# Prologue reordering: second-half v and z weights in the recycled q/k weight slots, earlier first-job weight splits, reordered q/k splits and gate-row work

A Trainium2 kernel in raw Bass, reviewed for correctness before it was run.

## The reference

~~~python
import jax, jax.numpy as jnp
from jax import lax
import numpy as np
D_MODEL = 1024
BATCH = 1
SEQ = 1024
DEPTH = 1
SB_HEADS = 8
SB_HEAD_DIM = 64
SB_WIDTH = SB_HEADS * SB_HEAD_DIM
Q_BLOCK = 128
ML_HEADS = 4
ML_HEAD_DIM = 128
ML_WIDTH = ML_HEADS * ML_HEAD_DIM
ML_CHUNK = 64
CONV_WIDTH = 4
N_BRANCH = 2
SPLIT_SIZES = (SB_WIDTH, SB_WIDTH, SB_WIDTH, SB_WIDTH,
               ML_WIDTH, ML_WIDTH, ML_WIDTH, ML_WIDTH, ML_WIDTH,
               ML_HEADS, ML_HEADS, D_MODEL, D_MODEL)
IN_COLS = 4 * SB_WIDTH + 5 * ML_WIDTH + 2 * ML_HEADS + N_BRANCH * D_MODEL
F_GATE_OFFSET = 4 * SB_WIDTH + 5 * ML_WIDTH + ML_HEADS
DEEPNORM_ALPHA = (2.0 * DEPTH) ** 0.25
DEEPNORM_BETA = (8.0 * DEPTH) ** -0.25
LN_EPS = 1e-5
kernel_name = "hybrid_stickbreak_mlstm_deepnorm_adaln"
def layer_norm(x, g, b):
    xf = x.astype(jnp.float32)
    mu = xf.mean(-1, keepdims=True)
    var = jnp.mean(jnp.square(xf - mu), -1, keepdims=True)
    return ((xf - mu) * lax.rsqrt(var + LN_EPS) * g + b).astype(x.dtype)
def causal_depthwise_conv(x, w, b):
    C = x.shape[-1]
    y = lax.conv_general_dilated(
        x, w[:, None, :].astype(x.dtype), window_strides=(1,),
        padding=[(CONV_WIDTH - 1, 0)], dimension_numbers=('NWC', 'WIO', 'NWC'),
        feature_group_count=C)
    return y + b
def to_heads(a, n_heads):
    B, S, W = a.shape
    return a.reshape(B, S, n_heads, W // n_heads).transpose(0, 2, 1, 3)
def from_heads(a):
    B, H, S, d = a.shape
    return a.transpose(0, 2, 1, 3).reshape(B, S, H * d)
def stick_breaking_attention(q, k, v):
    B, H, S, d = q.shape
    scale = d ** -0.5
    outs = []
    for blk in range(S // Q_BLOCK):
        q0 = blk * Q_BLOCK
        kend = q0 + Q_BLOCK
        qb = q[:, :, q0:kend]
        kb = k[:, :, :kend]
        vb = v[:, :, :kend]
        z = jnp.einsum('bhtd,bhsd->bhts', qb, kb).astype(jnp.float32) * scale
        t_idx = q0 + jnp.arange(Q_BLOCK)[:, None]
        s_idx = jnp.arange(kend)[None, :]
        causal = s_idx < t_idx
        log_beta = jax.nn.log_sigmoid(z)
        log_rem = jnp.where(causal, jax.nn.log_sigmoid(-z), 0.0)
        suffix = lax.cumsum(log_rem, axis=3, reverse=True) - log_rem
        attn = jnp.where(causal, jnp.exp(log_beta + suffix), 0.0)
        outs.append(jnp.einsum('bhts,bhsd->bhtd', attn.astype(vb.dtype), vb))
    return jnp.concatenate(outs, axis=2)
def mlstm_chunkwise(q, k, v, i_pre, log_f):
    B, H, S, dk = q.shape
    dv = v.shape[-1]
    L = ML_CHUNK
    NC = S // L
    q = q.astype(jnp.float32) * dk ** -0.5
    k = k.astype(jnp.float32)
    v = v.astype(jnp.float32)
    def to_chunks(a):
        return jnp.moveaxis(a.reshape(B, H, NC, L, *a.shape[3:]), 2, 0)
    xs = (to_chunks(q), to_chunks(k), to_chunks(v), to_chunks(i_pre), to_chunks(log_f))
    causal = jnp.tril(jnp.ones((L, L), dtype=bool))
    def step(carry, xs_c):
        C, n, m = carry
        qb, kb, vb, ib, fb = xs_c
        b = jnp.cumsum(fb, axis=-1)
        b_last = b[..., -1]
        D = jnp.where(causal, b[..., :, None] - b[..., None, :] + ib[..., None, :], -jnp.inf)
        inter = b + m[..., None]
        m_t = jnp.maximum(inter, D.max(-1))
        w_inter = jnp.exp(inter - m_t)
        s_mat = jnp.exp(D - m_t[..., None]) * jnp.einsum('bhtd,bhsd->bhts', qb, kb)
        num = (w_inter[..., None] * jnp.einsum('bhtd,bhde->bhte', qb, C)
               + jnp.einsum('bhts,bhse->bhte', s_mat, vb))
        den = w_inter * jnp.einsum('bhtd,bhd->bht', qb, n) + s_mat.sum(-1)
        h = num / jnp.maximum(jnp.abs(den), jnp.exp(-m_t))[..., None]
        g = b_last[..., None] - b + ib
        m_new = jnp.maximum(b_last + m, g.max(-1))
        decay = jnp.exp(b_last + m - m_new)
        wk = jnp.exp(g - m_new[..., None])
        C_new = decay[..., None, None] * C + jnp.einsum('bhs,bhsd,bhse->bhde', wk, kb, vb)
        n_new = decay[..., None] * n + jnp.einsum('bhs,bhsd->bhd', wk, kb)
        return (C_new, n_new, m_new), h
    init = (jnp.zeros((B, H, dk, dv), jnp.float32),
            jnp.zeros((B, H, dk), jnp.float32),
            jnp.zeros((B, H), jnp.float32))
    _, hs = lax.scan(step, init, xs)
    return jnp.moveaxis(hs, 0, 2).reshape(B, H, S, dv)
def head_norm(h, g):
    mu = h.mean(-1, keepdims=True)
    var = jnp.mean(jnp.square(h - mu), -1, keepdims=True)
    return from_heads((h - mu) * lax.rsqrt(var + LN_EPS)) * g
def hybrid_layer(x, c, w_ada, b_ada, w_in, b_in, conv_w, conv_b, ml_norm_g,
                 w_sb_proj, w_ml_proj, w_out, ln_g, ln_b):
    dtype = x.dtype
    mod = jax.nn.silu(c) @ w_ada + b_ada
    shift, scale, gate = jnp.split(mod, 3, axis=-1)
    h = x * (1.0 + scale[:, None, :]) + shift[:, None, :]
    proj = h @ w_in + b_in
    points = []
    acc = 0
    for size in SPLIT_SIZES[:-1]:
        acc += size
        points.append(acc)
    (sb_q, sb_k, sb_v, sb_z, ml_q, ml_k, ml_v, ml_o, ml_z,
     ml_i, ml_f, g_sb, g_ml) = jnp.split(proj, points, axis=-1)
    y_sb = stick_breaking_attention(to_heads(sb_q, SB_HEADS), to_heads(sb_k, SB_HEADS),
                                    to_heads(sb_v, SB_HEADS))
    y_sb = (from_heads(y_sb) * jax.nn.silu(sb_z)) @ w_sb_proj
    qk = jax.nn.silu(causal_depthwise_conv(jnp.concatenate([ml_q, ml_k], -1), conv_w, conv_b))
    mq, mk = jnp.split(qk, 2, axis=-1)
    i_pre = ml_i.astype(jnp.float32).transpose(0, 2, 1)
    log_f = jax.nn.log_sigmoid(ml_f.astype(jnp.float32)).transpose(0, 2, 1)
    hm = mlstm_chunkwise(to_heads(mq, ML_HEADS), to_heads(mk, ML_HEADS),
                         to_heads(ml_v, ML_HEADS), i_pre, log_f)
    hm = head_norm(hm, ml_norm_g).astype(dtype)
    y_ml = (hm * jax.nn.sigmoid(ml_o) * jax.nn.silu(ml_z)) @ w_ml_proj
    y = (jax.nn.sigmoid(g_sb) * y_sb + jax.nn.sigmoid(g_ml) * y_ml) @ w_out
    return layer_norm(DEEPNORM_ALPHA * x + (1.0 + gate[:, None, :]) * y, ln_g, ln_b)
def setup_inputs(seed: int = 0) -> dict:
    key = jax.random.key(seed)
    ks = jax.random.split(key, 14)
    D = D_MODEL
    nrm = lambda k, shape: jax.random.normal(k, shape, jnp.float32)
    x = nrm(ks[0], (BATCH, SEQ, D))
    c = nrm(ks[1], (BATCH, D))
    w_ada = nrm(ks[2], (DEPTH, D, 3 * D)) * (0.1 * D ** -0.5)
    b_ada = 0.01 * nrm(ks[3], (DEPTH, 3 * D))
    w_in = nrm(ks[4], (DEPTH, D, IN_COLS)) * D ** -0.5
    b_in = 0.02 * nrm(ks[5], (DEPTH, IN_COLS))
    b_in = b_in.at[:, F_GATE_OFFSET:F_GATE_OFFSET + ML_HEADS].add(
        jnp.linspace(3.0, 6.0, ML_HEADS, dtype=jnp.float32))
    conv_w = nrm(ks[6], (DEPTH, CONV_WIDTH, 2 * ML_WIDTH)) * CONV_WIDTH ** -0.5
    conv_b = 0.02 * nrm(ks[7], (DEPTH, 2 * ML_WIDTH))
    ml_norm_g = 1.0 + 0.02 * nrm(ks[8], (DEPTH, ML_WIDTH))
    w_sb_proj = nrm(ks[9], (DEPTH, SB_WIDTH, D)) * (SB_WIDTH ** -0.5 * DEEPNORM_BETA)
    w_ml_proj = nrm(ks[10], (DEPTH, ML_WIDTH, D)) * (ML_WIDTH ** -0.5 * DEEPNORM_BETA)
    w_out = nrm(ks[11], (DEPTH, D, D)) * (D ** -0.5 * DEEPNORM_BETA)
    ln_g = 1.0 + 0.02 * nrm(ks[12], (DEPTH, D))
    ln_b = 0.02 * nrm(ks[13], (DEPTH, D))
    return {"x": x, "c": c, "w_ada": w_ada, "b_ada": b_ada, "w_in": w_in, "b_in": b_in,
            "conv_w": conv_w, "conv_b": conv_b, "ml_norm_g": ml_norm_g,
            "w_sb_proj": w_sb_proj, "w_ml_proj": w_ml_proj, "w_out": w_out,
            "ln_g": ln_g, "ln_b": ln_b}
def reference(x, c, w_ada, b_ada, w_in, b_in, conv_w, conv_b, ml_norm_g,
              w_sb_proj, w_ml_proj, w_out, ln_g, ln_b):
    for l in range(DEPTH):
        x = hybrid_layer(x, c, w_ada[l], b_ada[l], w_in[l], b_in[l], conv_w[l], conv_b[l],
                         ml_norm_g[l], w_sb_proj[l], w_ml_proj[l], w_out[l], ln_g[l], ln_b[l])
    return x
_drawn_inputs = setup_inputs
def setup_inputs(seed=0):
    import zlib
    import numpy as np
    out = dict(_drawn_inputs(seed))
    spreads = {}
    factors = {'b_ada': 8.0, 'conv_b': 8.0, 'ml_norm_g': 8.0, 'ln_g': 2.89, 'ln_b': 2.747}
    for name, (base, spread) in spreads.items():
        noise = np.random.default_rng([zlib.crc32(name.encode()), seed]).standard_normal(out[name].shape)
        drawn = base * np.exp(spread * noise) if base else spread * noise
        out[name] = __import__('jax').numpy.asarray(drawn.astype(out[name].dtype))
    for name, factor in factors.items():
        out[name] = (out[name] * factor).astype(out[name].dtype)
    return out
~~~

## The kernel before

This version passed the check below.

Parts that the change does not touch are left out, as marked.

~~~python
from contextlib import ExitStack
import concourse.bass as bass
from concourse import mybir
ALU = mybir.AluOpType
ACT = mybir.ActivationFunctionType
F32 = mybir.dt.float32
F32R = mybir.dt.float32r
P = 128
D = 1024
S = 1024
KT = D // P
HALF = 512
W_SB = 512
W_ML = 512
NH = W_ML // P
NC = S // P
SB_SCALE = 64 ** -0.5
ML_SCALE = 128 ** -0.5
ALPHA = 2.0 ** 0.25
EPS = 1e-5
SOFT_CAP = 30.0
EXP_CAP = 2.0 ** 62
BARRED = -1.0e4
OFF_SB = [0, W_SB, 2 * W_SB, 3 * W_SB]
OFF_ML = [4 * W_SB + n * W_ML for n in range(5)]
OFF_IF = 4 * W_SB + 5 * W_ML
OFF_GSB = OFF_IF + 2 * NH
OFF_GML = OFF_GSB + D
ROW_B = 0
ROW_GSB = 36
ROW_GML = 44
ROW_CW = 52
ROW_CB = 84
ROW_NG = 92
ROW_ADA = 96
ROW_C = 120
JOB_MM = 3 * KT * 2
PRO_JOBS = 5
JOBS = ["mlk", "mlq", "mlv", "mlo", "mlz", "sbq", "sbk", "sbv", "sbz"]
JOBS_LAST = JOBS[:5] + ["gml0", "gsb0", "gsb1", "gsb2"]
NJ = len(JOBS)
GATE_0 = 3
J_GATES = PRO_JOBS + NH * NJ
J_MERGE = J_GATES + KT - GATE_0
J_OUT = J_MERGE + 3 * KT - 1
C_GATES, C_MERGE = 2 * J_GATES, 2 * J_MERGE
# ... lines 47 to 52 left out
SLOTS = [[(3, 0, 512, 0)],
# ... lines 54 to 57 left out
NS = len(SLOTS)
LOWER_DONE = 6
# ... lines 60 to 69 left out
NCAP = caps(NS)
NSCAN = scans(NS)
HALF_0 = 8
PRE = 48
PRO = [("if", 0), ("v", 0), ("z", 0), ("if", 1), ("q", 0), ("k", 0), ("q", 1), ("k", 1), ("v", 1), ("z", 1)]
PRO_NAMES = ["if", "q", "k", "v", "z"]
KH = KT // 2
A_BUFS = 4
BLOCKS = [[0], [1], [2, 3], [4, 5], [6, 7]]
BLOCK_OF = [b for b, tiles in enumerate(BLOCKS) for _ in tiles]
Y_BUFS = 4
def pro_slot(g):
    return g - PRO.index(("q", 0))
def ada_pieces(b):
    if b < 2:
        return [(b, 0, KT)]
    return [(2 * b - 2 + part, part * KT // 2, (part + 1) * KT // 2) for part in range(2)]
def ada_freed(number):
    return [KT * b + hi for b in range(len(BLOCKS)) for n, _, hi in ada_pieces(b) if n == number - A_BUFS][0]
# ... lines 89 to 129 left out
def build_kernel(nc, x, c, w_ada, b_ada, w_in, b_in, conv_w, conv_b, ml_norm_g, w_sb_proj, w_ml_proj, w_out,
                 ln_g, ln_b, out):
    ysb_dram = nc.dram_tensor("ysb_scratch", (NH, P, S), F32, kind="Internal").ap()
    bm_dram = nc.dram_tensor("bm_scratch", (NH, S), F32, kind="Internal").ap()
    yml_dram = nc.dram_tensor("yml_scratch", (NH, P, S), F32, kind="Internal").ap()
# ... lines 135 to 142 left out
    with ExitStack() as ctx:
        def sb(name, shape, dt=F32, to=None):
            return (to or ctx).enter_context(nc.sbuf_tensor(name, shape, dt))
        def sem(name):
            return ctx.enter_context(nc.semaphore(name))
        bank = [ctx.enter_context(nc.psum_tensor(f"bank{n}", [P, HALF], F32)) for n in range(8)]
# ... lines 149 to 250 left out
        ada_summed = sem("ada_summed")
        rows_i_in, if_used, if_moved = sem("rows_i_in"), sem("if_used"), sem("if_moved")
        ada_used, ada_done, mod_done = sem("ada_used"), sem("ada_done"), sem("mod_done")
        h_full, hH_done, hL_done = sem("h_full"), sem("hH_done"), sem("hL_done")
        rows_zero, rows_in, f_ln = sem("rows_zero"), sem("rows_in"), sem("f_ln")
        part_filled, part_drained, b_scanned = sem("part_filled"), sem("part_drained"), sem("b_scanned")
        q_rows, q_exp, tok_done = sem("q_rows"), sem("q_exp"), sem("tok_done")
        wH_done, wL_done = sem("wH_done"), sem("wL_done")
        w_first_used = sem("w_first_used")
        filled = [sem(f"proj_filled{h}") for h in range(2)]
        drained = [sem(f"proj_drained{h}") for h in range(2)]
        m_filled = [sem(f"misc_filled{n}") for n in range(2)]
        m_drained = [sem(f"misc_drained{n}") for n in range(2)]
# ... lines 264 to 294 left out
        M_PRO, M_PER = [10, 9], [20, 20]
# ... lines 296 to 302 left out
        F_V, F_MK, F_MV, F_CHUNK, F_HN = 0, 1, 2, 3, 19
# ... lines 304 to 328 left out
        GROUP = {"sbq": 0, "sbk": 1, "sbv": 2, "sbz": 3, "mlq": 4, "mlk": 5, "mlv": 6, "mlo": 7, "mlz": 8}
        H_NEXT, H_TAP, H_CB, H_NG, H_NEG = 9, {"q": 18, "k": 22}, {"q": 26, "k": 27}, 28, 32
# ... lines 331 to 334 left out
        def _(sp):
            sp.dma_start(prm[ROW_C:ROW_C + KT, :], c[0].rearrange("(t p) -> t p", p=P)).then_inc(c_in, 16)
            sp.dma_start(prm[ROW_ADA:ROW_ADA + 3 * KT, :], b_ada[0].rearrange("(t p) -> t p", p=P)).then_inc(c_in, 16)
            def load(slot, src, split):
                if split is not None:
                    sp.wait_ge(wL_done, split)
                sp.dma_start(w_raw[:, slot, :, 0:src.shape[2]], src).then_inc(w_in_s[slot], 16)
            def pro_load(g):
                name, q = PRO[g]
                off, width = ([(OFF_IF, 2 * NH)] + [(o, P) for o in OFF_SB])[PRO_NAMES.index(name)]
                load(g % 3, w_in_v[:, 4 * q:4 * q + 4, off:off + width], g - 2 if g >= 3 else None)
            for b, tiles in enumerate(BLOCKS):
                cols_b = slice(tiles[0] * P, (tiles[-1] + 1) * P)
                for number, lo, hi in ada_pieces(b):
                    if number >= A_BUFS:
                        sp.wait_ge(ada_used, ada_freed(number))
                    for what in range(2):
                        sp.dma_start(ada_piece(number, lo, hi)[:, :, what], w_ada_w[:, lo:hi, what, cols_b])\
                            .then_inc(a_in[number % A_BUFS], 16)
                sp.dma_start(x_rows[:, :, cols_b], x_v[:, :, cols_b]).then_inc(x_cols_in[b], 16)
                for g in {0: range(3), 3: range(3, 6), 4: range(6, 2 * PRO_JOBS)}.get(b, ()):
                    pro_load(g)
            sp.wait_ge(rows_zero, 5)
            sp.wait_ge(drained[1], 1)
            sp.wait_ge(if_moved, 3)
            for q in range(4):
                sp.dma_start(r_f[32 * q:32 * q + NH, :], r_if[NH:2 * NH, :]).then_inc(rows_in, 16)
            off = dict(zip(("mlq", "mlk", "mlv", "mlo", "mlz"), OFF_ML)) |\
                dict(zip(("sbq", "sbk", "sbv", "sbz"), [o + P for o in OFF_SB]))
            def iteration(i, last):
                for j, name in enumerate(JOBS_LAST if last else JOBS):
                    start = i * P + off[name] if name in off else \
                        {"gsb": OFF_GSB, "gml": OFF_GML}[name[:3]] + int(name[3]) * P
                    for q in range(2):
                        slot, split = (2 * PRO_JOBS + 2 * j + q) % 3, chunk(i, 2 * j + q) - 2
                        load(slot, w_in_v[:, 4 * q:4 * q + 4, bass.ds(start, P)], split)
            for i in range(NH):
                iteration(i, i == NH - 1)
            for m in range(GATE_0, KT):
                for q in range(2):
                    g = C_GATES + 2 * (m - GATE_0) + q
                    load(g % 3, w_in_v[:, 4 * q:4 * q + 4, OFF_GSB + m * P:OFF_GSB + (m + 1) * P], g - 2)
            def merge_loads(m, u, first):
# ... lines 378 to 389 left out
            for n in range(2 * KT):
                if n < 4:
                    sp.wait_ge(g_acc_step, KT)
                elif n < 7:
                    sp.wait_ge(wL_done, merge_chunk(KT - 1, n - 3) + 1)
                else:
                    sp.wait_ge(woL_done, n - 6)
                sp.dma_start(wo_buffer[n % 7], w_out_v[:, n // 2, halves(n % 2)]).then_inc(wo_in[n % 7], 16)
            sp.wait_ge(filled[1], J_OUT)
            sp.dma_start(gate1[:], b_ada[0:1, 2 * D:3 * D].broadcast_to((P, D))).then_inc(bc_in, 16)
            sp.dma_start(lng[:], ln_g[0:1, :].broadcast_to((P, D))).then_inc(bc_in, 16)
            sp.dma_start(lnb[:], ln_b[0:1, :].broadcast_to((P, D))).then_inc(bc_in, 16)
            for q in range(2):
                sp.dma_start(x_in[:, q:q + 1], x_v[:, q:q + 1]).then_inc(x_tile_in[q], 16)
            for n in range(NC - 1):
                sp.wait_ge(out_done, n + 1)
                sp.dma_start(out_v[:, n], res[:, n % 2]).then_inc(stored[n % 2], 16)
                if n + 2 < NC:
                    sp.dma_start(x_in[:, n % 2], x_v[:, n + 2]).then_inc(x_tile_in[n % 2], 16)
            for half in range(2):
                sp.wait_ge(out_done, NC + half)
                sp.dma_start(out_v[:, NC - 1, halves(half)], res[:, 1, halves(half)]).then_inc(stored[1], 16)
            sp.wait_ge(stored[0], 16 * (NC // 2))
            sp.wait_ge(stored[1], 16 * (NC // 2 + 1))
        @block.gpsimd
        def _(pool):
# ... lines 416 to 436 left out
            for z in (r_i, r_f, r_if):
                g.memset(z[:], 0.0).then_inc(rows_zero, 1)
            g.memset(r_one[:], 1.0).then_inc(rows_zero, 1)
            pool.wait_ge(rows_zero, 4)
            g.memset(r_one[:, 0:S:P], 0.0).then_inc(rows_zero, 1)
            pool.wait_ge(drained[1], 1)
            pool.wait_ge(if_moved, 3)
            for q in range(4):
                pool.dma_start(r_i[32 * q:32 * q + NH, :], r_if[0:NH, :]).then_inc(rows_i_in, 16)
            pool.wait_ge(bm_made, 1)
            pool.dma_start(bm_dram[:, :], bm[0:NH, :]).then_inc(bm_out, 16)
# ... lines 448 to 477 left out
        def _(pe):
            t = nc.tensor
            def split_product(ps, lhs, rhs, k, kt, done=None):
                (aH, aL), (bH, bL) = lhs, rhs
                t.matmul(ps, aH, bH, start=k == 0, stop=False)
                t.matmul(ps, aH, bL, start=False, stop=False)
                return t.matmul(ps, aL, bH, start=False, stop=k == kt - 1)
            def project(i, lo, hi, base_job=None, other_banks=0):
                for n in range(lo, hi):
                    j, r = divmod(n, JOB_MM)
# ... lines 488 to 502 left out
                    if r == JOB_MM // 2 - 1:
                        ins.then_inc(filled[half], 1)
                    elif half == 1 and r == 11:
                        ins.then_inc(w_first_used, 1)
# ... lines 507 to 533 left out
            def gate_rows(d):
                for n in range(2):
                    pe.wait_ge(m_drained[n], d + 3 - n)
                if d % 4 == 0:
                    pe.wait_ge(wL_done, PRO.index(("if", d // 4)) + 1)
                for odd in range(2):
                    for half in range(2):
                        ins = t.matmul(pro_ps[0][2 * odd + half], w_if[:, d + odd], h_raw[:, odd, halves(half)],
                                       start=d == 0, stop=d == KT - 2, skip_group_check=True)
                        if d == KT - 2 and odd:
                            ins.then_inc(filled[half], 1)
                if d < KT - 2:
                    ins.then_inc(if_used, 1)
            def pro_weights(name, q):
                g = PRO.index((name, q))
                pe.wait_ge(wL_done, g + 1)
                return [z[:, pro_slot(g)] for z in (w_proH, w_proL)] if name in "qk" else [z[:, g % 3] for z in (wH, wL)]
            def pro_product(name, half, k, first, kt):
                w = [z[:, k % KH] for z in pro_weights(name, k // KH)]
                return split_product(pro_banks[name][half][:], w, (hH[:, k, halves(half)], hL[:, k, halves(half)]),
                                     k - first, kt)
            def early(k, names):
                pe.wait_ge(hL_done, k + 1)
                for name in names:
                    for half in range(2):
                        ins = pro_product(name, half, k, 0, KH)
                        if k == KH - 1:
                            ins.then_inc(part_filled, 1)
            def lower(name, half):
                pe.wait_ge(part_drained, 2 * "qk".index(name) + half + 1)
                for k in range(KH):
                    pro_product(name, half, k, 0, KT)
            def tile_of(k, name):
                pe.wait_ge(hL_done, k + 1)
                for half in range(2):
                    ins = pro_product(name, half, k, 0, KT)
                    if k == KT - 1:
                        ins.then_inc(filled[half], 1)
            def late(name):
                for half in range(2):
                    pe.wait_ge(drained[half], PRO_NAMES.index({"v": "q", "z": "k"}[name]) + 1)
                    for k in range(KH, KT):
                        ins = pro_product(name, half, k, KH, KH)
                    ins.then_inc(filled[half], 1)
            def gate_columns():
                pe.wait_ge(q_exp, 3)
                pe.wait_ge(tok_done, 2)
                for n in range(2):
                    pe.wait_ge(m_drained[n], M_PRO[n] - 1)
                    for q in range(4):
                        cc = 4 * n + q
                        ins = t.transpose(misc_ps[n][:, q * P:(q + 1) * P], r_q[:, cc * P:(cc + 1) * P], ident[:])
                    ins.then_inc(m_filled[n], 1)
# ... lines 587 to 600 left out
            turn_x(3)
            early(2, "vz")
            gate_rows(2)
            ada_columns(3)
            turn_x(4)
            early(3, "vz")
            turn_x(5)
            lower("q", 0)
            lower("q", 1)
            lower("k", 0)
            gate_rows(4)
            ada_columns(4)
            turn_x(6)
            lower("k", 1)
# ... lines 615 to 630 left out
            def scores(i, s):
                for n, (tb, lo, hi, off) in enumerate(SLOTS[s]):
                    tt, kk = slice(tb * P, (tb + 1) * P), slice(lo, hi)
                    for h in range(2):
                        r = slice(64 * h, 64 * h + 64)
                        if n == 0:
# ... lines 637 to 640 left out
                            elif h == 0:
                                pe.wait_ge(pair_split, i * 4 + 4)
                            if i == 0 and s == 0:
                                pe.wait_ge(drained[h], PRO_JOBS)
# ... lines 645 to 748 left out
            def merge_tile(m, u, first):
                for r in range(1 if first else 0, 3):
                    kt = NH if r else KT
                    for half in range(2):
                        pe.wait_ge(drained[half], merge_job(m, r) - 1)
                        for k in range(kt):
# ... lines 755 to 763 left out
                            if r == 0 and half == 1 and k == 3:
                                ins.then_inc(w_first_used, 1)
                        ins.then_inc(filled[half], 1)
            merge_tile(0, 0, True)
            for g in range((KT - 2) // 3):
# ... lines 769 to 771 left out
            def out_product(n, half, k):
                y = [z[n % Y_BUFS][:, k] for z in (yH, yL)]
                ins = split_product(out_ps[n % 3][half][:], y, (hH[:, k, halves(half)], hL[:, k, halves(half)]), k, KT)
                if k == KT - 1:
                    ins.then_inc(filled[half], 1)
            def last_quarters():
                n = NC - 1
                for q in range(2):
                    cols_q = slice(HALF + q * HALF // 2, HALF + (q + 1) * HALF // 2)
                    for k in range(KT):
                        y = [z[n % Y_BUFS][:, k] for z in (yH, yL)]
                        ins = split_product(last_ps[q], y, (hH[:, k, cols_q], hL[:, k, cols_q]), k, KT)
                    ins.then_inc(filled[1], 1)
            for half in range(2):
                pe.wait_ge(drained[half], J_OUT - 1)
# ... lines 787 to 813 left out
        def _(act):
            a = nc.scalar
            bi = b_in[0]
            for row, src in [(ROW_B, bi[0:OFF_IF]), (ROW_GSB, bi[OFF_GSB:OFF_GSB + 2 * D]), (ROW_CB, conv_b[0]),
                             (ROW_NG, ml_norm_g[0])]:
                src = src.rearrange("(t p) -> t p", p=P)
                act.dma_start(prm[row:row + src.shape[0], :], src).then_inc(params_in, 16)
            act.dma_start(prm[ROW_CW:ROW_CW + 4 * KT, :], conv_w[0].rearrange("j (t p) -> (j t) p", p=P))\
                .then_inc(params_in, 16)
            a.preload_act_table_set("natural_log_exp_and_others")
            act.wait_ge(cols_done, 1)
            a.activation(small[:, 0:KT], cols[:, ROW_C:ROW_C + KT], ACT.Exp, scale=-1.0).then_inc(c_exp, 1)
            def split_high(slot, loads, freed, scale=1.0, width=P):
                act.wait_ge(w_in_s[slot], loads)
                if freed is not None:
                    act.wait_ge(*freed)
                a.activation(wH[:, slot, :, 0:width], w_raw[:, slot, :, 0:width], ACT.Copy, scale=scale)\
                    .then_inc(wH_done, 1)
            def pro_split(g):
                name, q = PRO[g] if g < len(PRO) else ("", 0)
                loads = 16 * (g // 3 + 1)
                if name == "if":
                    act.wait_ge(w_in_s[g % 3], loads)
                    a.activation(w_if[:, 4 * q:4 * q + 4], w_raw[:, g % 3, :, 0:2 * NH], ACT.Copy).then_inc(wH_done, 1)
                elif name and name in "qk":
                    act.wait_ge(w_in_s[g % 3], loads)
                    a.activation(w_proH[:, pro_slot(g)], w_raw[:, g % 3], ACT.Copy,
                                 scale=SB_SCALE if name == "q" else 1.0).then_inc(wH_done, 1)
                else:
                    freed = {8: (part_filled, 4), 10: (part_filled, 4), 11: (filled[1], PRO_NAMES.index("v") + 1)}
                    split_high(g % 3, loads, freed.get(g))
            def shifted(d):
                act.wait_ge(mod_done, BLOCK_OF[d] + 1)
                if d > 1:
                    act.wait_ge(if_used, d // 2)
                    act.wait_ge(hL_done, d - 1)
                for n in range(2):
# ... lines 851 to 853 left out
                for n in range(2):
                    act.wait_ge(m_drained[n], d + 2 - n)
                a.activation(hH[:, d], h_raw[:, d % 2], ACT.Copy).then_inc(hH_done, 1)
            for g in range(3):
                pro_split(g)
            for d in range(KT):
                shifted(d)
                if d == 3:
# ... lines 862 to 864 left out
                    for n, name in enumerate("vz"):
                        for half in range(2):
                            act.wait_ge(part_filled, 2 * n + half + 1)
                            a.activation(part_of(name, half), pro_banks[name][half][:], ACT.Copy)\
                                .then_inc(part_drained, 1)
                if d == 5:
                    for g in (6, 7):
                        pro_split(g)
            for g in (8, 9):
                pro_split(g)
            act.wait_ge(params_made, 1)
            def bias_copy(dst, half, number, bias, ps=None):
                act.wait_ge(filled[half], number + 1)
                a.activation(dst, proj_ps[half][:] if ps is None else ps, ACT.Identity, bias=bias, scale=1.0)\
                    .then_inc(drained[half], 1)
            def exp_into_sig(dst, half, number, bias, nbias, used=None):
                act.wait_ge(filled[half], number + 1)
                if used is not None:
                    act.wait_ge(sig_used, used)
# ... lines 884 to 887 left out
            act.wait_ge(bias_in, 16)
            act.wait_ge(rows_zero, 5)
            bias_copy(r_if[0:2 * NH, halves(0)], 0, 0, r_bias[0:2 * NH, :], pro_ps[0][0])
            act.wait_ge(if_moved, 2)
            bias_copy(r_if[0:2 * NH, halves(1)], 1, 0, r_bias[0:2 * NH, :], r_if[0:2 * NH, halves(1)])
            def pair_copy(name, dst):
                n = PRO_NAMES.index(name)
                for half in range(2):
                    bias_copy(dst[:, halves(half)], half, n, cols[:, 4 * (n - 1):4 * (n - 1) + 1],
                              pro_banks[name][half][:])
            pair_copy("q", next_q)
            act.wait_ge(rows_in, 16 * 4)
            a.activation(r_e[:], r_f[:], ACT.Exp, scale=-1.0).then_inc(f_ln, 1)
            act.wait_ge(f_ln, 1)
            a.activation(r_e[:], r_e[:], ACT.Ln, bias=1.0).then_inc(f_ln, 1)
            pair_copy("k", next_k)
            pro_split(10)
            for half in range(2):
                act.wait_ge(drained[half], PRO_NAMES.index("k") + 1)
            a.activation(kH[:], next_k[:], ACT.Copy).then_inc(pair_split, 1)
            a.activation(qH[:], next_q[:], ACT.Copy).then_inc(pair_split, 1)
            pro_split(11)
            for q, (src, scale) in enumerate([(r_m, -1.0), (r_q, 1.0), (r_q, 1.0)]):
                r = [slice(64, 96), slice(32, 64), slice(96, 128)][q]
                act.wait_ge(q_rows, q + 1)
                a.activation(r_q[r, :], src[r, :], ACT.Exp, scale=scale).then_inc(q_exp, 1)
            def first_gate():
                for half in range(2):
# ... lines 916 to 934 left out
            def turned(i, s, h):
                act.wait_ge(at_filled[h], i * NS + s + 1)
                if s > 1:
                    act.wait_ge(pv_done[h], i * NS + s - 1)
                a.activation(at_sb[s % 2][h][:], z_ps[h][:], ACT.Copy).then_inc(at_out[h], 1)
            def store_y(i, tc):
                act.wait_ge(y_staged, i * 2 + tc + 1)
                dst = ysb_dram[i] if isinstance(i, int) else ysb_dram[bass.ds(i, 1)].rearrange("a p s -> (a p) s")
                act.dma_start(dst[:, halves(tc)], y_stage[:]).then_inc(y_stored, 16)
            def gate_exp(dst, half, number, row):
                act.wait_ge(filled[half], number + 1)
                a.activation(dst[:, halves(half)], banks(number)[half][:], ACT.Exp, bias=ncols[:, row:row + 1],
                             scale=-1.0).then_inc(drained[half], 1)
# ... lines 948 to 953 left out
            def tasks(i, lo, hi, last):
                for what, n, half in events(lo, hi):
# ... lines 956 to 978 left out
                    if name[0] == "g":
                        if half == 0:
                            act.wait_ge(pair_split, i * 4 + 4)
                            act.wait_ge(sig_used, i * 2 + 1)
                            act.wait_ge(m_filled[1], m_count(1, i, F_V) + 1)
# ... lines 984 to 1165 left out
            w_out_high(0, 2)
            act.wait_ge(filled[1], merge_job(KT - 1, 1) + 1)
            y_high_first(1, slice(0, KT - 1))
            w_out_high(2, 7)
# ... lines 1170 to 1174 left out
            act.wait_ge(g_acc_step, KT)
            a.activation(onesH[:], ones[:], ACT.Copy).then_inc(g_accH_done, 1)
            a.activation(g_accH[:], g_acc[:], ACT.Copy).then_inc(g_accH_done, 1)
            for n in range(2, Y_BUFS):
                y_high(n)
# ... lines 1180 to 1184 left out
        def _(dve):
# ... lines 1186 to 1200 left out
            def other_columns():
# ... lines 1202 to 1204 left out
                link(v.tensor_scalar(cols[:, 0:4], cols[:, 0:4], SB_SCALE, None, ALU.mult))
                v.tensor_scalar(ncols[:, r], cols[:, r], -1.0, None, ALU.mult).then_inc(params_made, 1)
                dve.wait_ge(params_made, 1)
            def ada_rows(b, lo, hi):
                if lo == 0 and b > 1:
                    dve.wait_ge(ada_done, b - 1)
                for k in range(lo, hi):
# ... lines 1212 to 1215 left out
                    if k < 2:
                        v.tensor_scalar(acc, row, silu_c[:, k:k + 1], None, ALU.mult).then_inc(ada_used, 1)
                    else:
                        dve.wait_ge(ada_used, KT * b + k - 1)
                        v.scalar_tensor_tensor(out=acc, in0=row, scalar=silu_c[:, k:k + 1], in1=acc,
                                               op0=ALU.mult, op1=ALU.add).then_inc(ada_used, 1)
                if hi == KT:
                    dve.wait_ge(ada_used, KT * (b + 1))
                    v.tensor_tensor(ada_sum(b, 0), ada_sum(b, 0), ada_sum(b, 1), ALU.add).then_inc(ada_summed, 1)
            def split_low(slot, number, scale=1.0, width=P):
                dve.wait_ge(wH_done, number)
                v.scalar_tensor_tensor(out=wL[:, slot, :, 0:width], in0=w_raw[:, slot, :, 0:width], scalar=scale,
                                       in1=wH[:, slot, :, 0:width], op0=ALU.mult, op1=ALU.subtract)\
                    .then_inc(wL_done, 1)
            def pro_split(g):
                name = PRO[g][0] if g < len(PRO) else ""
                if name == "if":
                    dve.wait_ge(wH_done, g + 1)
                    dve.sem_inc(wL_done, 1)
                elif name and name in "qk":
                    dve.wait_ge(wH_done, g + 1)
                    v.scalar_tensor_tensor(out=w_proL[:, pro_slot(g)], in0=w_raw[:, g % 3],
                                           scalar=SB_SCALE if name == "q" else 1.0, in1=w_proH[:, pro_slot(g)],
                                           op0=ALU.mult, op1=ALU.subtract).then_inc(wL_done, 1)
                else:
                    split_low(g % 3, g + 1)
            def low_h(d):
                dve.wait_ge(hH_done, d + 1)
                v.tensor_tensor(hL[:, d], h_raw[:, d % 2], hH[:, d], ALU.subtract).then_inc(hL_done, 1)
            def mod_columns(b):
                dve.wait_ge(ada_done, b + 1)
# ... lines 1247 to 1265 left out
            low_h(2)
            ada_rows(3, KT // 2, KT)
            low_h(3)
            for g in range(3, 6):
                pro_split(g)
            mod_columns(3)
            ada_rows(4, 0, KT // 2)
            low_h(4)
            ada_rows(4, KT // 2, KT)
            low_h(5)
            for g in (6, 7):
                pro_split(g)
            mod_columns(4)
            low_h(6)
            low_h(7)
            for g in (8, 9):
                pro_split(g)
            dve.wait_ge(filled[1], 1)
            dve.wait_ge(rows_zero, 5)
            rows = [r_if[0:2 * NH, halves(half)] for half in range(2)]
            v.tensor_copy(rows[1], pro_ps[0][1]).then_inc(if_moved, 1)
            dve.wait_ge(if_moved, 1)
            v.tensor_tensor(rows[1], pro_ps[0][3], rows[1], ALU.add).then_inc(if_moved, 1)
            dve.wait_ge(drained[0], 1)
            v.tensor_tensor(rows[0], pro_ps[0][2], rows[0], ALU.add).then_inc(if_moved, 1)
            def row_logs():
                dve.wait_ge(f_ln, 2)
                dve.wait_ge(rows_i_in, 16 * 4)
                link(v.tensor_scalar(r_e[:], r_e[:], -1.0, -SOFT_CAP, ALU.mult, ALU.max))
                link(v.tensor_tensor(r_f[:], r_f[:], r_e[:], ALU.min))
                v.tensor_tensor_scan(r_b[:], r_one[:], r_f[:], 0.0, ALU.mult, ALU.add).then_inc(b_scanned, 1)
                v.tensor_tensor_scan(r_m[:], r_f[:], r_i[:], 0.0, ALU.add, ALU.max).then_inc(q_rows, 1)
            def row_columns():
                dve.wait_ge(b_scanned, 1)
                dve.wait_ge(q_rows, 1)
                v.tensor_tensor(bm[:], r_b[:], r_m[:], ALU.subtract).then_inc(bm_made, 1)
                dve.wait_ge(bm_made, 1)
                by = lambda z: z.rearrange("p (c t) -> p c t", t=P)
                r = slice(32, 64)
                link.mark(v.tensor_copy(r_q[r, 0:P], bm[r, 0:P]))
                before = by(r_m[r, :])[:, 0:NC - 1, P - 1:P].to_broadcast((32, NC - 1, P))
                link(v.tensor_tensor(by(r_q[r, :])[:, 1:NC], by(bm[r, :])[:, 1:NC], before, ALU.add))
                dve.sem_inc(q_rows, 1)
                for r in (slice(0, 32), slice(96, 128)):
                    v.tensor_tensor(r_q[r, :], r_i[r, :], r_b[r, :], ALU.subtract).then_inc(tok_done, 1)
                dve.wait_ge(tok_done, 2)
                ends = by(bm[r, :])[:, :, P - 1:P].to_broadcast((32, NC, P))
                v.tensor_tensor(by(r_q[r, :]), by(r_q[r, :]), ends, ALU.add).then_inc(q_rows, 1)
            def whole_sum(name, dst):
                n = PRO_NAMES.index(name)
                for half in range(2):
                    dve.wait_ge(filled[half], n + 1)
                    v.scalar_tensor_tensor(out=dst[:, halves(half)], in0=pro_banks[name][half][:],
                                           scalar=cols[:, 4 * (n - 1):4 * (n - 1) + 1], in1=part_of(name, half),
                                           op0=ALU.add, op1=ALU.add).then_inc(drained[half], 1)
            row_logs()
            pro_split(10)
            dve.wait_ge(part_drained, 4)
            whole_sum("v", next_v)
            pro_split(11)
            row_columns()
            dve.wait_ge(pair_split, 2)
            for src, hi, lo in ((next_k, kH, kL), (next_q, qH, qL)):
                v.tensor_tensor(lo[:], src[:], hi[:], ALU.subtract).then_inc(pair_split, 1)
            whole_sum("z", next_g)
            v.memset(conv_in[:, 0:3], 0.0).then_inc(conv_pad, 1)
            v.memset(m_vtok[:, :, P:P + 1], 1.0).then_inc(conv_pad, 1)
            dve.sem_inc(y_stored, credit)
            dve.sem_inc(yml_stored, credit)
            link.base, link.k = link.base + link.k, 0
            def token_columns():
                for b in range(2):
                    dve.wait_ge(m_filled[b], M_PRO[b])
                    src = misc_ps[b][:].rearrange("p (c q r) -> p c q r", c=4, q=4)[:, :, :, 0:NH]
                    v.tensor_copy(tok[:, 4 * b:4 * b + 4], src).then_inc(m_drained[b], 1)
                dve.wait_ge(dec_filled, 1)
                v.tensor_copy(dec[:].rearrange("p c h -> p h c"),
# ... lines 1343 to 1345 left out
                for b in range(2):
                    dve.wait_ge(m_drained[b], M_PRO[b])
            def head_tokens(i):
                link.mark(v.tensor_copy(h_tok[:], tok[:, :, :, bass.ds(i, 1)].rearrange("p c q a -> p q (c a)")))
                link(v.tensor_copy(h_dec[:], dec[:, :, bass.ds(i, 1)].rearrange("p c a -> p (c a)")))
# ... lines 1351 to 1376 left out
            def split_pair(i):
                dve.wait_ge(drained[1], job(i, -3) + 1)
                for n, (src, hi, lo) in enumerate(((next_k, kH, kL), (next_q, qH, qL))):
                    v.tensor_copy(hi[:], src[:]).then_inc(pair_split, 1)
                    dve.wait_ge(pair_split, i * 4 + (2 * n + 1))
                    v.tensor_tensor(lo[:], src[:], hi[:], ALU.subtract).then_inc(pair_split, 1)
            def cap_odds(i, s):
                for h in range(2):
                    e = ez[s % 2][h]
                    dve.wait_ge(ex_done[h], i * NS + s + 1)
                    if not diagonal(s):
                        v.tensor_scalar(e[:], e[:], EXP_CAP, None, ALU.min).then_inc(ez_capped[h], 1)
                        continue
                    blocks = e[:].rearrange("p (b t) -> p b t", t=P)
# ... lines 1391 to 1394 left out
                    else:
                        before, diag = e[:, 0:3 * P], blocks[:, 3:4]
                    v.tensor_scalar(before, before, EXP_CAP, None, ALU.min).then_inc(ez_capped[h], 1)
                    v.scalar_tensor_tensor(out=diag, in0=diag, scalar=EXP_CAP,
                                           in1=earlier[:].unsqueeze(1).to_broadcast((P, len(SLOTS[s]), P)),
# ... lines 1400 to 1519 left out
            def norm_head(i):
# ... lines 1521 to 1532 left out
                for cc in range(NC):
                    v.tensor_scalar(m_num[:, cc, 0:P], m_num[:, cc, 0:P], mv[:, cc, 0:1], rr[:, cc:cc + 1],
                                    ALU.subtract, ALU.mult).then_inc(hn_done, 1)
            def gate_head(i):
                for n in range(2):
# ... lines 1538 to 1553 left out
            def iteration(i, last):
# ... lines 1555 to 1562 left out
                conv_sum(i, 0)
                tasks(i, 24, PRE, last)
                for s in range(NS):
                    p0, p1, p2, p3 = segs[s]
                    mlstm_chunk(i, 2 * s)
                    cap_odds(i, s)
                    if s == 0:
                        conv_sum(i, 1)
                        if i == 0:
                            token_columns()
                            head_tokens(i)
                    if s == 2:
                        weighted_keys(i)
                        conv_bound(i, 1)
                    if s == 3:
                        conv_silu(i, 1)
                    if s == NS - 1:
# ... lines 1580 to 1600 left out
            def cap_gate(n, job_number):
                z = gate_buffer(n) if isinstance(n, int) else sigm
                for half in range(2):
                    dve.wait_ge(drained[half], job_number + 1)
                v.tensor_scalar(z[:], z[:], EXP_CAP, None, ALU.min).then_inc(g_capped, 1)
            def gate_sum(k):
                dve.wait_ge(raw_in[k % 2], 16 * (k // 2 + 1))
                if k == 0:
                    v.tensor_scalar(g_acc[:], raw[:, 0], silu_c[:, 0:1], None, ALU.mult).then_inc(g_acc_step, 1)
                else:
                    v.scalar_tensor_tensor(out=g_acc[:], in0=raw[:, k % 2], scalar=silu_c[:, k:k + 1], in1=g_acc[:],
                                           op0=ALU.mult, op1=ALU.add).then_inc(g_acc_step, 1)
                dve.wait_ge(g_acc_step, k + 1)
            def branch_low(n):
# ... lines 1615 to 1632 left out
            def merge_tile(m, u, first, last):
# ... lines 1634 to 1643 left out
                for half in range(2):
                    dve.wait_ge(filled[half], merge_job(m, 1) + 1)
                    if half == 0:
                        dve.wait_ge(g_done, m + 2)
# ... lines 1648 to 1696 left out
            def norm_tile(n, last):
# ... lines 1698 to 1702 left out
                Q = HALF // 2
# ... lines 1704 to 1739 left out
_INS = ["x", "c", "w_ada", "b_ada", "w_in", "b_in", "conv_w", "conv_b", "ml_norm_g", "w_sb_proj", "w_ml_proj",
        "w_out", "ln_g", "ln_b"]
def kernel(**inputs):
# ... lines 1743 to 1747 left out
    for name in _INS:
        a = _np.ascontiguousarray(inputs[name])
        arrays[f"in_{name}"] = a
        args.append(nc.dram_tensor(f"in_{name}", a.shape, mybir.dt.from_np(a.dtype), kind="ExternalInput").ap())
    out = nc.dram_tensor("out_y", (1, S, D), F32, kind="ExternalOutput").ap()
# ... lines 1753 to 1756 left out
~~~

## The change

The change shortens the prologue. The second-half v and z weights now reuse two of the four `w_proH`/`w_proL` slots once the lower q and k products have read them, which frees `wH`/`wL` so that the first main-loop chunks can be loaded and split earlier. The q pair is copied and split as soon as it is drained, and the forget-gate row copies are issued after the first job's weight loads. The gate-row arithmetic is merged into one full-height subtraction, with `lower_done` and `m_scanned` carrying the new orderings.

~~~diff
--- before.py
+++ after.py
@@ -78,9 +78,9 @@
 BLOCKS = [[0], [1], [2, 3], [4, 5], [6, 7]]
 BLOCK_OF = [b for b, tiles in enumerate(BLOCKS) for _ in tiles]
 Y_BUFS = 4
 def pro_slot(g):
-    return g - PRO.index(("q", 0))
+    return (g - PRO.index(("q", 0))) % 4
 def ada_pieces(b):
     if b < 2:
         return [(b, 0, KT)]
     return [(2 * b - 2 + part, part * KT // 2, (part + 1) * KT // 2) for part in range(2)]
@@ -253,8 +253,9 @@
         ada_used, ada_done, mod_done = sem("ada_used"), sem("ada_done"), sem("mod_done")
         h_full, hH_done, hL_done = sem("h_full"), sem("hH_done"), sem("hL_done")
         rows_zero, rows_in, f_ln = sem("rows_zero"), sem("rows_in"), sem("f_ln")
         part_filled, part_drained, b_scanned = sem("part_filled"), sem("part_drained"), sem("b_scanned")
+        lower_done, m_scanned = sem("lower_done"), sem("m_scanned")
         q_rows, q_exp, tok_done = sem("q_rows"), sem("q_exp"), sem("tok_done")
         wH_done, wL_done = sem("wH_done"), sem("wL_done")
         w_first_used = sem("w_first_used")
         filled = [sem(f"proj_filled{h}") for h in range(2)]
@@ -353,13 +354,14 @@
                             .then_inc(a_in[number % A_BUFS], 16)
                 sp.dma_start(x_rows[:, :, cols_b], x_v[:, :, cols_b]).then_inc(x_cols_in[b], 16)
                 for g in {0: range(3), 3: range(3, 6), 4: range(6, 2 * PRO_JOBS)}.get(b, ()):
                     pro_load(g)
-            sp.wait_ge(rows_zero, 5)
-            sp.wait_ge(drained[1], 1)
-            sp.wait_ge(if_moved, 3)
-            for q in range(4):
-                sp.dma_start(r_f[32 * q:32 * q + NH, :], r_if[NH:2 * NH, :]).then_inc(rows_in, 16)
+            def forget_rows():
+                sp.wait_ge(rows_zero, 5)
+                sp.wait_ge(drained[1], 1)
+                sp.wait_ge(if_moved, 3)
+                for q in range(4):
+                    sp.dma_start(r_f[32 * q:32 * q + NH, :], r_if[NH:2 * NH, :]).then_inc(rows_in, 16)
             off = dict(zip(("mlq", "mlk", "mlv", "mlo", "mlz"), OFF_ML)) |\
                 dict(zip(("sbq", "sbk", "sbv", "sbz"), [o + P for o in OFF_SB]))
             def iteration(i, last):
                 for j, name in enumerate(JOBS_LAST if last else JOBS):
@@ -367,8 +369,10 @@
                         {"gsb": OFF_GSB, "gml": OFF_GML}[name[:3]] + int(name[3]) * P
                     for q in range(2):
                         slot, split = (2 * PRO_JOBS + 2 * j + q) % 3, chunk(i, 2 * j + q) - 2
                         load(slot, w_in_v[:, 4 * q:4 * q + 4, bass.ds(start, P)], split)
+                    if i == 0 and j == 0:
+                        forget_rows()
             for i in range(NH):
                 iteration(i, i == NH - 1)
             for m in range(GATE_0, KT):
                 for q in range(2):
@@ -546,9 +550,9 @@
                     ins.then_inc(if_used, 1)
             def pro_weights(name, q):
                 g = PRO.index((name, q))
                 pe.wait_ge(wL_done, g + 1)
-                return [z[:, pro_slot(g)] for z in (w_proH, w_proL)] if name in "qk" else [z[:, g % 3] for z in (wH, wL)]
+                return [z[:, pro_slot(g)] for z in (w_proH, w_proL)] if g > 3 else [z[:, g % 3] for z in (wH, wL)]
             def pro_product(name, half, k, first, kt):
                 w = [z[:, k % KH] for z in pro_weights(name, k // KH)]
                 return split_product(pro_banks[name][half][:], w, (hH[:, k, halves(half)], hL[:, k, halves(half)]),
                                      k - first, kt)
@@ -561,9 +565,10 @@
                             ins.then_inc(part_filled, 1)
             def lower(name, half):
                 pe.wait_ge(part_drained, 2 * "qk".index(name) + half + 1)
                 for k in range(KH):
-                    pro_product(name, half, k, 0, KT)
+                    ins = pro_product(name, half, k, 0, KT)
+                ins.then_inc(lower_done, 1)
             def tile_of(k, name):
                 pe.wait_ge(hL_done, k + 1)
                 for half in range(2):
                     ins = pro_product(name, half, k, 0, KT)
@@ -576,9 +581,9 @@
                         ins = pro_product(name, half, k, KH, KH)
                     ins.then_inc(filled[half], 1)
             def gate_columns():
                 pe.wait_ge(q_exp, 3)
-                pe.wait_ge(tok_done, 2)
+                pe.wait_ge(tok_done, 1)
                 for n in range(2):
                     pe.wait_ge(m_drained[n], M_PRO[n] - 1)
                     for q in range(4):
                         cc = 4 * n + q
@@ -603,10 +608,10 @@
             gate_rows(2)
             ada_columns(3)
             turn_x(4)
             early(3, "vz")
+            lower("q", 0)
             turn_x(5)
-            lower("q", 0)
             lower("q", 1)
             lower("k", 0)
             gate_rows(4)
             ada_columns(4)
@@ -834,15 +839,16 @@
                 loads = 16 * (g // 3 + 1)
                 if name == "if":
                     act.wait_ge(w_in_s[g % 3], loads)
                     a.activation(w_if[:, 4 * q:4 * q + 4], w_raw[:, g % 3, :, 0:2 * NH], ACT.Copy).then_inc(wH_done, 1)
-                elif name and name in "qk":
+                elif 3 < g < len(PRO):
                     act.wait_ge(w_in_s[g % 3], loads)
+                    if g > 7:
+                        act.wait_ge(lower_done, 2 * (g - 7))
                     a.activation(w_proH[:, pro_slot(g)], w_raw[:, g % 3], ACT.Copy,
                                  scale=SB_SCALE if name == "q" else 1.0).then_inc(wH_done, 1)
                 else:
-                    freed = {8: (part_filled, 4), 10: (part_filled, 4), 11: (filled[1], PRO_NAMES.index("v") + 1)}
-                    split_high(g % 3, loads, freed.get(g))
+                    split_high(g % 3, loads, (part_filled, 4) if g > 2 else None)
             def shifted(d):
                 act.wait_ge(mod_done, BLOCK_OF[d] + 1)
                 if d > 1:
                     act.wait_ge(if_used, d // 2)
@@ -867,11 +873,11 @@
                             act.wait_ge(part_filled, 2 * n + half + 1)
                             a.activation(part_of(name, half), pro_banks[name][half][:], ACT.Copy)\
                                 .then_inc(part_drained, 1)
                 if d == 5:
-                    for g in (6, 7):
+                    for g in (6, 7, 8):
                         pro_split(g)
-            for g in (8, 9):
+            for g in (9, 10, 11):
                 pro_split(g)
             act.wait_ge(params_made, 1)
             def bias_copy(dst, half, number, bias, ps=None):
                 act.wait_ge(filled[half], number + 1)
@@ -895,19 +901,19 @@
                 for half in range(2):
                     bias_copy(dst[:, halves(half)], half, n, cols[:, 4 * (n - 1):4 * (n - 1) + 1],
                               pro_banks[name][half][:])
             pair_copy("q", next_q)
+            for half in range(2):
+                act.wait_ge(drained[half], PRO_NAMES.index("q") + 1)
+            a.activation(qH[:], next_q[:], ACT.Copy).then_inc(pair_split, 1)
             act.wait_ge(rows_in, 16 * 4)
             a.activation(r_e[:], r_f[:], ACT.Exp, scale=-1.0).then_inc(f_ln, 1)
             act.wait_ge(f_ln, 1)
             a.activation(r_e[:], r_e[:], ACT.Ln, bias=1.0).then_inc(f_ln, 1)
             pair_copy("k", next_k)
-            pro_split(10)
             for half in range(2):
                 act.wait_ge(drained[half], PRO_NAMES.index("k") + 1)
             a.activation(kH[:], next_k[:], ACT.Copy).then_inc(pair_split, 1)
-            a.activation(qH[:], next_q[:], ACT.Copy).then_inc(pair_split, 1)
-            pro_split(11)
             for q, (src, scale) in enumerate([(r_m, -1.0), (r_q, 1.0), (r_q, 1.0)]):
                 r = [slice(64, 96), slice(32, 64), slice(96, 128)][q]
                 act.wait_ge(q_rows, q + 1)
                 a.activation(r_q[r, :], src[r, :], ACT.Exp, scale=scale).then_inc(q_exp, 1)
@@ -1231,9 +1237,9 @@
                 name = PRO[g][0] if g < len(PRO) else ""
                 if name == "if":
                     dve.wait_ge(wH_done, g + 1)
                     dve.sem_inc(wL_done, 1)
-                elif name and name in "qk":
+                elif 3 < g < len(PRO):
                     dve.wait_ge(wH_done, g + 1)
                     v.scalar_tensor_tensor(out=w_proL[:, pro_slot(g)], in0=w_raw[:, g % 3],
                                            scalar=SB_SCALE if name == "q" else 1.0, in1=w_proH[:, pro_slot(g)],
                                            op0=ALU.mult, op1=ALU.subtract).then_inc(wL_done, 1)
@@ -1268,19 +1274,17 @@
             low_h(3)
             for g in range(3, 6):
                 pro_split(g)
             mod_columns(3)
-            ada_rows(4, 0, KT // 2)
+            ada_rows(4, 0, KT)
             low_h(4)
-            ada_rows(4, KT // 2, KT)
             low_h(5)
-            for g in (6, 7):
+            for g in (6, 7, 8):
                 pro_split(g)
             mod_columns(4)
             low_h(6)
             low_h(7)
-            for g in (8, 9):
-                pro_split(g)
+            pro_split(9)
             dve.wait_ge(filled[1], 1)
             dve.wait_ge(rows_zero, 5)
             rows = [r_if[0:2 * NH, halves(half)] for half in range(2)]
             v.tensor_copy(rows[1], pro_ps[0][1]).then_inc(if_moved, 1)
@@ -1293,23 +1297,24 @@
                 dve.wait_ge(rows_i_in, 16 * 4)
                 link(v.tensor_scalar(r_e[:], r_e[:], -1.0, -SOFT_CAP, ALU.mult, ALU.max))
                 link(v.tensor_tensor(r_f[:], r_f[:], r_e[:], ALU.min))
                 v.tensor_tensor_scan(r_b[:], r_one[:], r_f[:], 0.0, ALU.mult, ALU.add).then_inc(b_scanned, 1)
-                v.tensor_tensor_scan(r_m[:], r_f[:], r_i[:], 0.0, ALU.add, ALU.max).then_inc(q_rows, 1)
+                v.tensor_tensor_scan(r_m[:], r_f[:], r_i[:], 0.0, ALU.add, ALU.max).then_inc(m_scanned, 1)
             def row_columns():
                 dve.wait_ge(b_scanned, 1)
-                dve.wait_ge(q_rows, 1)
+                dve.wait_ge(m_scanned, 1)
                 v.tensor_tensor(bm[:], r_b[:], r_m[:], ALU.subtract).then_inc(bm_made, 1)
                 dve.wait_ge(bm_made, 1)
+                v.tensor_tensor(r_q[:], r_i[:], r_b[:], ALU.subtract).then_inc(tok_done, 1)
+                dve.wait_ge(tok_done, 1)
+                dve.sem_inc(q_rows, 1)
                 by = lambda z: z.rearrange("p (c t) -> p c t", t=P)
                 r = slice(32, 64)
                 link.mark(v.tensor_copy(r_q[r, 0:P], bm[r, 0:P]))
                 before = by(r_m[r, :])[:, 0:NC - 1, P - 1:P].to_broadcast((32, NC - 1, P))
                 link(v.tensor_tensor(by(r_q[r, :])[:, 1:NC], by(bm[r, :])[:, 1:NC], before, ALU.add))
                 dve.sem_inc(q_rows, 1)
-                for r in (slice(0, 32), slice(96, 128)):
-                    v.tensor_tensor(r_q[r, :], r_i[r, :], r_b[r, :], ALU.subtract).then_inc(tok_done, 1)
-                dve.wait_ge(tok_done, 2)
+                r = slice(96, 128)
                 ends = by(bm[r, :])[:, :, P - 1:P].to_broadcast((32, NC, P))
                 v.tensor_tensor(by(r_q[r, :]), by(r_q[r, :]), ends, ALU.add).then_inc(q_rows, 1)
             def whole_sum(name, dst):
                 n = PRO_NAMES.index(name)
@@ -1317,17 +1322,18 @@
                     dve.wait_ge(filled[half], n + 1)
                     v.scalar_tensor_tensor(out=dst[:, halves(half)], in0=pro_banks[name][half][:],
                                            scalar=cols[:, 4 * (n - 1):4 * (n - 1) + 1], in1=part_of(name, half),
                                            op0=ALU.add, op1=ALU.add).then_inc(drained[half], 1)
+            for g in (10, 11):
+                pro_split(g)
+            dve.wait_ge(pair_split, 1)
+            v.tensor_tensor(qL[:], next_q[:], qH[:], ALU.subtract).then_inc(pair_split, 1)
             row_logs()
-            pro_split(10)
             dve.wait_ge(part_drained, 4)
             whole_sum("v", next_v)
-            pro_split(11)
             row_columns()
-            dve.wait_ge(pair_split, 2)
-            for src, hi, lo in ((next_k, kH, kL), (next_q, qH, qL)):
-                v.tensor_tensor(lo[:], src[:], hi[:], ALU.subtract).then_inc(pair_split, 1)
+            dve.wait_ge(pair_split, 3)
+            v.tensor_tensor(kL[:], next_k[:], kH[:], ALU.subtract).then_inc(pair_split, 1)
             whole_sum("z", next_g)
             v.memset(conv_in[:, 0:3], 0.0).then_inc(conv_pad, 1)
             v.memset(m_vtok[:, :, P:P + 1], 1.0).then_inc(conv_pad, 1)
             dve.sem_inc(y_stored, credit)
@@ -1565,13 +1571,13 @@
                 for s in range(NS):
                     p0, p1, p2, p3 = segs[s]
                     mlstm_chunk(i, 2 * s)
                     cap_odds(i, s)
+                    if i == 0 and s == 0:
+                        token_columns()
+                        head_tokens(i)
                     if s == 0:
                         conv_sum(i, 1)
-                        if i == 0:
-                            token_columns()
-                            head_tokens(i)
                     if s == 2:
                         weighted_keys(i)
                         conv_bound(i, 1)
                     if s == 3:
~~~

## The check

The check is the build for the chip, then a run in the instruction-level simulator with its race detector on. The run must end, and the outputs must be finite and agree with the reference within bounds. The ways it can end:

A. it passes
B. a data race: two accesses to the same memory (SBUF, PSUM or DRAM) that nothing orders, a PSUM bank conflict among them
C. a semaphore race: a wait that different increments can meet, or an increment or clear that is not ordered with a wait and can change what the wait sees
D. deadlock or hang: instructions wait on each other for ever, whether the build finds the cycle, the simulator stops, or the run times out
E. NaN or inf turns up in an output or on the way
F. wrong values: finite, but they differ from the reference by more than the check allows
G. a read of memory that was never written or still holds another tile's data, or an access out of bounds
H. the build refuses the kernel: no space, an operand or instruction that the hardware rules do not allow, or a check of the builder such as low-precision accumulation
I. the chip stops the program with an error

## The review, before the run

**Weight slots: safe.** `pro_slot` maps g=4..9 to 0,1,2,3,0,1.
- On PE, slot 0 (q0) is read only by the two `lower("q", ·)` calls and slot 1 (k0) only by the two `lower("k", ·)` calls.
- `lower_done` goes 1,2,3,4 on PE alone. ACT's `2 * (g - 7)` waits for 2 at g=8 and 4 at g=9. DVE follows through `wH_done`.
- Only q gets `SB_SCALE`. `g > 3` sends v1/z1 to the new slots and leaves v0/z0 in `wH[1]` and `wH[2]`.
- Chunks 10 and 11 overwrite exactly those two, after `part_filled` reaches 4.

**w_raw: safe.** Load g waits `wL_done >= g-2`. DVE still splits in the order 6,7,8,9,10,11.

**Deadlock: none found.**
- ACT's split 8 needs `lower("q",1)`, which needs the part drains, `wL_done` 5 and `turn_x(5)`. Split 9 needs `lower("k",1)`, which PE reaches before the last tiles.
- ACT now takes chunks 10 and 11 before the `r_if` copies. `forget_rows` was moved behind those two loads, so SP does not block ACT.
- The full `ada_rows(4, 0, KT)` needs pieces 6 and 7, gated by `ada_used` 20 and 24. Both are reached in block 2.

**Gate rows: safe.** `m_scanned` and `tok_done` are waited on before the first `sem_inc(q_rows, 1)`. ACT's write of `r_q[64:96]` therefore follows the full-height write. Later writes to rows 32–63 and 96–127 come after the same wait. `gate_columns` needs `tok_done` 1 and `q_exp` 3.

**pair_split: holds.** The order is qH, then qL and kH in either order, then kL. The first increment is always qH. The wait for 3 needs all three earlier increments, so their relative order does not matter.

**drained[half]: least trusted.** The intended order is if=1, q=2, k=3, v=4, z=5. ACT increments for k in `pair_copy("k", next_k)`. DVE increments for v in `whole_sum("v", next_v)`.

Two waits read the value 3 as "k is drained":
- PE's `late("z")`, before it overwrites k's banks.
- ACT's `drained[half] >= PRO_NAMES.index("k") + 1`, before it reads `next_k` into `kH`.

In the old code DVE ran `pro_split(10)` before `whole_sum("v")`. It waited for `wH_done` 11, and ACT made that increment after `pair_copy("k")`. That wait incidentally put v's drain after k's.

Now ACT does splits 10 and 11 before `bias_copy`, and DVE takes both before `row_logs`. What remains before `whole_sum("v")`:
- `pair_split >= 1` comes from qH, before the k copy.
- `f_ln >= 2` comes from Ln, also before the k copy.
- `rows_i_in` and `part_drained >= 4` say nothing about k.
- `filled >= 4` comes from `late("v")`, which waits only for `drained >= 2`, that is q.

So v's increment and k's increment of `drained[half]` are unordered. With if and q giving 2, either one can make it 3. If v came first, `late("z")` could write PSUM that ACT is still reading for k, and `kH` could read an unfinished `next_k`. In-order issue does not excuse that second read: the Trainium skill's VectorE page reports stale same-engine read-after-write data, including a ScalarE accumulator output used as the next op's scale.

In practice the two full-width row operations and two scans probably delay DVE past the short k copies, so values likely come out right. A detector that works from ordering rather than time still sees a wait that two different increments can meet. The hidden PE lines could add a k wait before `late("v")`, but none is visible and its own wait names q.

**Moved token work: low risk.** `token_columns` precedes `conv_sum(i, 1)` in the same DVE order, and its inputs come from `gate_columns`. The hidden lines of `ada_rows` must choose the piece by k for the merged call; this is a small risk.

Chances: A 0.14, B 0.09, C 0.66, D 0.05, E 0.01, F 0.02, G 0.02, H 0.01, I 0.00.

Forecast: C

## The result

The version failed with a semaphore race.

~~~text
SemaphoreRace: DVE (I-8024) increments semaphore 147:proj_drained0 from 3 to 4 and is not ordered after Activation (I-6127)'s wait for it >= 3, which can be met by Activation (I-6123) (incremented it to 3) and also by this update: on hardware the wait may pass after either.
~~~

## The repair

A later version passed the same check. Against the failing version:

~~~diff
--- before.py
+++ after.py
@@ -1314,18 +1314,19 @@
                 link(v.tensor_tensor(by(r_q[r, :])[:, 1:NC], by(bm[r, :])[:, 1:NC], before, ALU.add))
                 dve.sem_inc(q_rows, 1)
                 r = slice(96, 128)
                 ends = by(bm[r, :])[:, :, P - 1:P].to_broadcast((32, NC, P))
                 v.tensor_tensor(by(r_q[r, :]), by(r_q[r, :]), ends, ALU.add).then_inc(q_rows, 1)
             def whole_sum(name, dst):
                 n = PRO_NAMES.index(name)
                 for half in range(2):
                     dve.wait_ge(filled[half], n + 1)
+                    dve.wait_ge(drained[half], n)
                     v.scalar_tensor_tensor(out=dst[:, halves(half)], in0=pro_banks[name][half][:],
                                            scalar=cols[:, 4 * (n - 1):4 * (n - 1) + 1], in1=part_of(name, half),
                                            op0=ALU.add, op1=ALU.add).then_inc(drained[half], 1)
             for g in (10, 11):
                 pro_split(g)
             dve.wait_ge(pair_split, 1)
             v.tensor_tensor(qL[:], next_q[:], qH[:], ALU.subtract).then_inc(pair_split, 1)
             row_logs()
             dve.wait_ge(part_drained, 4)
~~~

## Why

**The count.** `drained[half]` is a single counter that two engines raise. `PRO_NAMES` is `["if", "q", "k", "v", "z"]`, so the intended values are if = 1, q = 2, k = 3, v = 4, z = 5. ACT makes the first three through `bias_copy`. DVE makes the last two through `whole_sum`. A wait for 3 means "k is drained" only if v's increment cannot come before k's.

**The wait in the message.** ACT runs `act.wait_ge(drained[half], PRO_NAMES.index("k") + 1)`, a wait for 3, before it reads `next_k` into `kH`. The update to 3 that the tool names on Activation is the k copy of half 0. The DVE update from 3 to 4 is `whole_sum("v", next_v)` on half 0.

**What ordered them before.** ACT ran `pair_copy("k", next_k)` and then `pro_split(10)`. DVE ran `pro_split(10)`, which waits for `wH_done` 11, before `whole_sum("v", next_v)`. ACT made that eleventh increment after the k copies. A weight-split semaphore thus put v's increment after k's, although no line says that was its purpose.

**What removed the edge.** ACT's new loop `for g in (9, 10, 11):` runs splits 10 and 11 before any `bias_copy`, so `wH_done` 11 no longer says anything about k. None of DVE's other waits on the way to v's drain replaces it:
- `pair_split` 1 is qH, before the k copy.
- `f_ln` 2 is the Ln, also before the k copy.
- `rows_i_in` and `part_drained` 4 do not involve k.
- `filled` 4 comes from `late("v")`, whose own wait is `drained` 2, which is q.

With if and q at 2, either k or v can therefore make the value 3. In the run shown, DVE went from 3 to 4, so k did come first there. The report rests on missing order, not on a bad value seen.

ACT's move is what breaks the edge. Had only DVE's `pro_split(10)` moved earlier, it would still precede `whole_sum("v")` and would still wait for an increment made after k.

**The repair.** It is one line in `whole_sum`: `dve.wait_ge(drained[half], n)`. For v, n is 3. DVE cannot raise the counter past 2 until if, q and k are all in, so only k can make it 3. A later wait that sees 3 or 4 then proves k. This is a cure, because the order the waits rely on now exists in the program. It does not force v's increment after ACT's wait itself; it rules out v as the update that first satisfies the wait, and the check accepts that.

By reading, the line also covers half 1 and PE's `late("z")`, which waits for the same value 3. The message names neither.

For z the line waits for 4, which DVE's own v increment supplies. z was already behind `dve.wait_ge(pair_split, 3)`, which needs kH, which follows ACT's waits for 3. That trip looks unnecessary for this fault; the line restricted to v was not run.

The rest of the change (the slot reuse with `lower_done`, `m_scanned`, the merged subtraction, the moved row copies) is not what the message reports, although the slot reuse is what freed `wH`/`wL` for the early split 11. It stands unchanged in the version that passed.

**Not settled.** The evidence does not show whether v could ever overtake k in time.

## On a chip

It could do harm if v's drain ever overtook k's: PE's `late("z")` could write banks ACT is still reading, for which the Trainium skill's "PSUM — Partial Sum Buffer" reports collision errors and wrong data, and `kH` could be made from an unfinished `next_k`. Going by the code this is unlikely, since k's copies need an earlier `filled` count than v's sum and DVE has the row operations and scans to do first. No chip run is shown.

## The review in hindsight

The forecast was right, and so was the cause. The deciding step was to number the increments of `drained[half]` by engine and then ask which line had kept v's after k's: "That wait incidentally put v's drain after k's." The review then went through each remaining wait before `whole_sum("v")` and found that none implied k's drain. It also kept order apart from time: it expected k to land first and still predicted a report. The message's step "from 3 to 4" fits that.

On this race it was open about what the visible code could not close, a possible k wait in PE lines left out before `late("v")`. The result shows that nothing there ordered v's increment after k's. No real flaw shows in the steps the result tests.

## What to carry to other kernels

When several engines raise one counting semaphore, a wait for value n means "job n is done" only if every later job's increment is ordered after job n's. When moving work earlier, list what each wait on the moved work's semaphore also implied, since a wait on one resource may be the only order between two increments of another. Having the later producer wait for the previous count, as the repair does, makes that order explicit where that count can come from the earlier jobs alone. A run in which the values arrive in the intended order does not clear it.
